# YOCO transformer trunk: feed-forward layers, NSA attention and forgetting attention

A Trainium2 kernel in raw Bass, and a series of changes to it. Each change is traced through the code, then its result is given.

Weights arrive in 166 units through a ring of three `raw` slots; SyncE loads each unit with two DMAs, and from unit 3 on the load of unit u first waits for `s_lo` at u - 2 or more. ScalarE copies a unit into `whi` and raises `s_hi`, VectorE subtracts to get `wlo` and raises `s_lo`, and TensorE multiplies the high and low parts and raises `s_used`. In attention, TensorE computes scores per head pair n, VectorE adds the table and takes the maximum, ScalarE takes the exponential, and TensorE turns the probabilities through the two PSUM banks `tb` and multiplies them with the values. GpSimd builds the bias and decay tables and adds the attention branches. Every order between engines comes from explicit semaphores, such as those that count units, rounds or head pairs.

## The inputs

The reference program's inputs, by name, type and shape:

~~~text
x: float32 [1, 256, 1024]
norm_g: float32 [2, 3, 1024]
ffn_w_in: float32 [2, 2, 1024, 5632]
ffn_w_out: float32 [2, 2, 2816, 1024]
nsa_w_in: float32 [1, 1024, 2608]
nsa_cmp_pos: float32 [1, 2, 32, 64]
nsa_cmp_w1: float32 [1, 2, 2048, 256]
nsa_cmp_w2: float32 [1, 2, 256, 64]
nsa_w_out: float32 [1, 1024, 1024]
rel_bias: float32 [32, 16]
kv_norm_g: float32 [1024]
fox_w_kvf: float32 [1024, 2064]
fox_b_f: float32 [16]
fox_w_q: float32 [1, 1024, 1024]
fox_w_out: float32 [1, 1024, 1024]
final_g: float32 [1024]
~~~

## The kernel

This version passes the check below. Parts that the changes do not touch are left out, as marked.

~~~python
import math
from contextlib import ExitStack
import numpy as np
import concourse.bass as bass
from concourse import mybir
F32 = mybir.dt.float32
F32R = mybir.dt.float32r
BF16 = mybir.dt.bfloat16
ALU = mybir.AluOpType
ACT = mybir.ActivationFunctionType
AX = mybir.AxisListType
P = 128
SEQ, D = 256, 1024
NT = SEQ // P
KT = D // P
H, DH = 16, 64
G = 4
KVD = G * DH
DFF = 2816
FC = 256
NJ = DFF // FC
CMP_BLOCK, CMP_STRIDE, CMP_HIDDEN = 32, 16, 256
NCMP = (SEQ - CMP_BLOCK) // CMP_STRIDE + 1
GN = G * NCMP
HN = 8 * NCMP
NB, MAXD = 32, 128
NG = 3 * H
EPS = 1e-6
NEG = -1e30
SCALE = DH ** -0.5
CW = 512
UNIT = 4 * CW
RING = 3
FFN_UNITS = 3 * NJ
U_FFN0 = 0
U_NSA = U_FFN0 + FFN_UNITS
U_CMP = [U_NSA + 6, U_NSA + 10]
U_NSAQ = [U_NSA + 8, U_NSA + 12]
U_NSA_OUT = U_NSA + 14
U_FFN1 = U_NSA_OUT + 4
U_KV = U_FFN1 + FFN_UNITS
U_FFN2 = U_KV + 8
U_FOXQ = U_FFN2 + FFN_UNITS
U_FOX_OUT = U_FOXQ + 4
U_FFN3 = U_FOX_OUT + 4
U_END = U_FFN3 + FFN_UNITS
U_FFN = [U_FFN0, U_FFN1, U_FFN2, U_FFN3]
TURNS = ["ffn0", "nsa", "ffn1", "kv", "ffn2", "fox", "ffn3"]
GAIN = {"ffn0": 0, "nsa": 1, "ffn1": 2, "ffn2": 3, "fox": 4, "ffn3": 5, "kv": 6}
NORMS = ["ffn0", "nsa", "ffn1", "kv", "fox", "ffn3", "final"]
ADDS = ["ffn0", "nsa", "ffn1", "ffn2", "fox", "ffn3"]
TILE0 = ["nsa", "kv", "fox"]
ADD_BEFORE = {"nsa": "ffn0", "ffn1": "nsa", "kv": "ffn1", "fox": "ffn2", "ffn3": "fox", "final": "ffn3"}
def added(name, t, half):
    before = ADD_BEFORE[name]
    return 4 * ADDS.index(before) + (2 * t + half if before.startswith("ffn") else 2 * half + t) + 1
CMP_PIECES = [(0, 0), (1, 0), (0, 1), (1, 1)]
# ... lines 58 to 65 left out
def yoco_trunk(nc, x, norm_g, ffn_w_in, ffn_w_out, nsa_w_in, nsa_cmp_pos, nsa_cmp_w1, nsa_cmp_w2,
               nsa_w_out, rel_bias, kv_norm_g, fox_w_kvf, fox_b_f, fox_w_q, fox_w_out, final_g, out):
    ctx = ExitStack()
    with ctx:
        def sb(name, shape, dt=F32):
            return ctx.enter_context(nc.sbuf_tensor(name, shape, dt))
        def ps(name):
            return ctx.enter_context(nc.psum_tensor(name, [P, 512], F32))
        def sem(name):
            return ctx.enter_context(nc.semaphore(name))
# ... lines 76 to 256 left out
        scratch_b = nc.dram_tensor("bias_rows_dram", [16, H, 512], F32).ap()
        scratch_c = nc.dram_tensor("neg_c_dram", [H, SEQ], F32).ap()
        block = ctx.enter_context(nc.Block())
        @block.sync
        def _(sp):
            def load(u, halves, number=None):
                if number is not None or u >= RING:
                    sp.wait_ge(s_lo, (u if number is None else number) - RING + 1)
                for dst, src in halves:
                    sp.dma_start(dst, src).then_inc(s_raw[u % RING], 16)
            def ffn_in(f, j, half, u):
                w = ffn_w_in[f // 2, f % 2][half * 512:(half + 1) * 512, :]
# ... lines 269 to 272 left out
            def ffn_out(f, j, u):
                w = ffn_w_out[f // 2, f % 2]
                r = raw[u % RING][:, :].rearrange("p (k n) -> p k n", k=2)
                return [(r[:, k, :], w[bass.ds(j * FC + k * P, P), :]) for k in range(2)]
# ... lines 277 to 320 left out
        def _(pe):
# ... lines 322 to 331 left out
            def three(o, lh, ll, rh, rl, start, stop):
                pe.matmul(o, lh, rh, start=start, stop=False, skip_group_check=True)
                pe.matmul(o, lh, rl, start=False, stop=False, skip_group_check=True)
                return pe.matmul(o, ll, rh, start=False, stop=stop, skip_group_check=True)
# ... lines 336 to 344 left out
            def unit_in(slot, half, banks, need):
                pe.wait_ge(s_lo, need)
                for t in range(NT):
                    mm = rows4(slot, half, t, banks[t][:, :])
                mm.then_inc(s_used, 1)
            def unit(b, c, half, banks):
                u = b + 2 * c + half
                unit_in(u % RING, half, banks, u + 1)
            def first_chunk(b, banks, name):
                for t in range(NT):
                    for half in range(2):
# ... lines 356 to 360 left out
                        else:
                            pe.wait_ge(s_lo, u + 1)
                            mm = rows4(u % RING, half, t, banks[t][:, :])
                        if t == NT - 1:
# ... lines 365 to 369 left out
            def last_chunk(b, banks, following, banks_free=None):
                for t in range(NT):
                    for half in range(2):
                        u = b + half
                        pe.wait_ge(s_lo, u + 1)
                        mm = rows4(u % RING, half, t, banks[t][:, :])
                        if t == NT - 1:
# ... lines 377 to 383 left out
            def out_part(slot, t, k):
                for n in range(2):
                    mm = out_columns(slot, t, k, n)
                return mm
# ... lines 388 to 393 left out
            def out_last(slot, t):
                for n in range(2):
                    out_columns(slot, t, 0, n, True)
                    mm = out_columns(slot, t, 1, n, True)
                    mm.then_inc(s_used if (t, n) == (1, 1) else s_out_bank, 1)
            def copied(n):
                pe.wait_ge(s_nat_a, n)
                pe.wait_ge(s_nat_d, n)
# ... lines 402 to 408 left out
            def ffn(f, following=None):
# ... lines 410 to 420 left out
                with pe.Fori(1, NJ - 1) as j:
                    for half in range(2):
                        u = b + 2 + half
                        unit_in(u % RING, half, inb, 3 * (j - 1) + u + 1)
                    pe.wait_ge(s_lo, 3 * (j - 1) + b + 5)
                    pe.wait_ge(s_glo, j + h0)
                    slot = (b + 4) % RING
# ... lines 428 to 433 left out
                for t in range(NT):
                    for half in range(2):
                        pe.wait_ge(s_lo, u + half + 1)
                        mm = rows4((u + half) % RING, half, t, inb[t][:, :])
                        if t == NT - 1:
# ... lines 439 to 442 left out
                    if t == 0:
                        mm.then_inc(s_in0, 1)
                pe.wait_ge(s_lo, u + 3)
                out_part((u + 2) % RING, 0, 0)
                out_part((u + 2) % RING, 0, 1)
                pe.wait_ge(s_lo, u + 4)
                pe.wait_ge(s_glo, h0 + NJ)
                out_last((u + 3) % RING, 0)
# ... lines 451 to 472 left out
            def kv_round(r, kind, g0):
                round_(r, [lambda t, g=g: kd[:, t, kind, g].rearrange("p u d -> p (u d)")
                           for g in (g0, g0 + 1)])
            def pair_round(r, m, i):
                round_(r, [lambda t, p=p: m[:, t, p * P:(p + 1) * P] for p in (2 * i, 2 * i + 1)])
# ... lines 478 to 494 left out
            def values(n, n_first, v):
# ... lines 496 to 507 left out
                mm.then_inc(s_pv, 1)
            def items(n0, kidx, v, count, before, between):
                for i in range(1, count + 1):
                    if i + 1 < count:
                        scores(n0 + i + 1, kidx(i + 1), (i + 1) % 8)
                    if i in before:
                        before[i]()
                    if i < count:
                        turn_probs(n0 + i, n0)
                    if i >= 2:
                        values(n0 + i - 1, n0, v(i - 1))
                    if i in between:
                        between[i]()
            def turn_o(g, first):
                if g:
                    pe.wait_ge(s_olo, first + g)
                if first:
                    pe.wait_ge(s_on, 16 + 2 * g + 2)
                else:
                    pe.wait_ge(s_oadd, 2 * g + 2)
                for i in range(2):
                    for t in range(NT):
                        p = 2 * g + i
                        mm = pe.transpose(inb[1][:, i * SEQ + t * P:i * SEQ + (t + 1) * P],
                                          xn[:, t, p * P:(p + 1) * P], ident[:, :])
                mm.then_inc(s_ot, 1)
            def project_first(b, first):
                pe.wait_ge(s_lo, b + 1)
                pe.wait_ge(s_olo, first + 2)
                rows4(b % RING, 0, 0, acc[0][:, :])
            def project_out(b, first, following):
                rows4(b % RING, 0, 1, acc[1][:, :]).then_inc(s_used, 1)
                turn_o(3, first)
                pe.wait_ge(s_lo, b + 2)
                pe.wait_ge(s_olo, first + 3)
                rows4((b + 1) % RING, 1, 0, acc[0][:, :], (s_olo, first + 4))
                rows4((b + 1) % RING, 1, 1, acc[1][:, :]).then_inc(s_used, 1)
                last_chunk(b + 2, acc[2:4], following)
            def warm_up(n):
                for _ in range(n):
                    pe.transpose(acc[1][:, 0:P], ident[:, :], ident[:, :])
# ... lines 549 to 580 left out
            def compress(xk, i):
                u = U_CMP[xk] + i
                pe.wait_ge(s_lo, u + 1)
                for k in range(8):
                    c = 8 * i + k
                    col = slice(k * CMP_HIDDEN, (k + 1) * CMP_HIDDEN)
                    win = slice(c * GN, (c + 1) * GN)
                    mm = three(acc[xk][0:GN, 0:CMP_HIDDEN], win_hi[:, win], win_lo[:, win],
                               whi[u % RING][:, col], wlo[u % RING][:, col], c == 0, c == 15)
                mm.then_inc(s_used, 1)
            def turn_hidden(xk):
# ... lines 592 to 615 left out
            turn_hidden(1)
            def rounds_copied(n):
                pe.wait_ge(s_ra, n)
                pe.wait_ge(s_rd, n)
            def nsa_keys(i):
                return i // 2
            def nsa_values(i):
                g = i % 8 // 2
                return lambda k, h: vd[:, k, i // 8, g * DH:(g + 1) * DH]
            def fox_values(i):
                return lambda k, h: vf[:, k, (2 * i + h) * DH:(2 * i + h + 1) * DH]
            def cmp_layer2():
                for c in range(2):
                    pe.matmul(inb[1][:, 0:GN], w2k[:, c].rearrange("p u d -> p (u d)"), hidk[:, c, :],
                              start=c == 0, stop=c == 1)
                for e in range(2):
                    for c in range(2):
                        mm = pe.matmul(inb[1][0:HN, 64 + e * DH:64 + (e + 1) * DH],
                                       hidv_rows[:, c, e * HN:(e + 1) * HN], w2v[:, c, :],
                                       start=c == 0, stop=c == 1)
                mm.then_inc(s_cmp2, 1)
            def cmp_scores():
                pe.wait_ge(s_kcb, 1)
                for p in range(H // 2):
                    if p == H // 4:
                        rounds_copied(12)
                    for t in range(NT):
                        c0 = t * H * NCMP + 2 * p * NCMP
                        mm = pe.matmul(inb[1][:, c0:c0 + 2 * NCMP], qT[:, p, t * P:(t + 1) * P],
                                       kcb[:, p // 2].rearrange("p u n -> p (u n)"), start=True, stop=True)
                mm.then_inc(s_sc, 1)
            def cmp_turn():
                pe.wait_ge(s_cp, 1)
                for t in range(NT):
                    for e in range(2):
                        c0 = (t * H + 8 * e) * NCMP
                        mm = pe.transpose(inb[1][0:HN, (2 * t + e) * P:(2 * t + e + 1) * P],
                                          pc[:, c0:c0 + HN], ident[:, :])
                mm.then_inc(s_cpt, 1)
            def cmp_values(c):
                t, e = CMP_PIECES[c]
                if c == 0:
                    pe.wait_ge(s_cpc, 1)
                else:
                    pe.wait_ge(s_cog, c)
                pe.matmul(inb[1][:, :], pcT[:, 2 * t + e, :], vblk[:, e].rearrange("p h d -> p (h d)"),
                          start=True, stop=True).then_inc(s_co, 1)
            rounds_copied(10)
            scores(0, nsa_keys(0), 0)
            unit(U_NSAQ[1], 0, 1, acc[2:4])
            turn_probs(0, 0)
            pe.wait_ge(s_hidc, 2)
            cmp_layer2()
            copied(5)
            scores(1, nsa_keys(1), 1)
            values(0, 0, nsa_values(0))
            pair_round(10, xn, 2)
            pair_round(11, xn, 3)
            cmp_scores()
            items(0, nsa_keys, nsa_values, 16,
                  {15: lambda: project_first(U_NSA_OUT, 0)},
                  {4: cmp_turn, 6: lambda: cmp_values(0), 7: lambda: cmp_values(1),
                   8: lambda: cmp_values(2), 9: lambda: cmp_values(3), 11: lambda: turn_o(0, 0),
                   13: lambda: turn_o(1, 0), 15: lambda: turn_o(2, 0)})
            project_out(U_NSA_OUT, 0, "ffn1")
            ffn(1, "kv")
            first_chunk(U_KV, inb, "kv")
            pe.wait_ge(s_tailw, 4)
            pe.wait_ge(s_rstd_h, 1)
            for t in range(NT):
                pe.matmul(acc[3][0:H, t * P:(t + 1) * P], rstd_h[:, t, :], ident[:, :], start=True, stop=True)
            tail(H)
            unit(U_KV, 1, 0, acc[0:2])
# ... lines 689 to 702 left out
            def kv_banks_free():
                rounds_copied(16)
                pe.wait_ge(s_cq, 1)
            last_chunk(U_KV + 6, acc[0:2], "ffn2", kv_banks_free)
            ffn(2, "fox")
            first_chunk(U_FOXQ, acc[0:2], "fox")
            unit(U_FOXQ, 1, 0, inb)
            copied(10)
            pair_round(16, xn, 0)
            pair_round(17, xn, 1)
            rounds_copied(17)
            scores(16, 0, 0)
            scores(17, 1, 1)
            unit(U_FOXQ, 1, 1, inb)
            rounds_copied(18)
            turn_probs(16, 16)
            copied(11)
            values(16, 16, fox_values(0))
            pair_round(18, xn, 2)
            pair_round(19, xn, 3)
            items(16, lambda i: i, fox_values, 8,
                  {1: lambda: rounds_copied(20), 7: lambda: project_first(U_FOX_OUT, 4)},
                  {3: lambda: turn_o(0, 4), 5: lambda: turn_o(1, 4), 7: lambda: turn_o(2, 4)})
            project_out(U_FOX_OUT, 4, "ffn3")
            ffn(3)
        @block.scalar
        def _(act):
            def hi(u):
                if u >= U_END:
                    return
                act.wait_ge(s_raw[u % RING], 32 * (u // RING + 1))
                if u >= RING:
                    act.wait_ge(s_used, u - RING + 1)
                act.copy(whi[u % RING][:, :], raw[u % RING][:, :]).then_inc(s_hi, 1)
            def hi_loop(u, j):
                act.wait_ge(s_raw[u % RING], 32 * (j - 1) + 32 * (u // RING + 1))
                act.wait_ge(s_used, 3 * (j - 1) + u - RING + 1)
                act.copy(whi[u % RING][:, :], raw[u % RING][:, :]).then_inc(s_hi, 1)
            def squares(name, t):
                if name == "ffn0":
# ... lines 743 to 747 left out
            def rms(name):
                act.wait_ge(s_sumsq, NT * NORMS.index(name) + NT)
                act.activation(ss[:, NT:2 * NT], ss[:, 0:NT], ACT.Sqrt, bias=epst[:, :],
                               scale=1.0 / D).then_inc(s_rms, 1)
            def normed(name):
                act.wait_ge(s_rstd, NORMS.index(name) + 1)
# ... lines 754 to 761 left out
            def turned(name, t):
                for e in range(2):
                    turned_half(name, t, e)
            def o_hi(g, first):
                act.wait_ge(s_ot, first + g + 1)
                act.copy(thi[:, 2 * g:2 * g + 2, :].rearrange("p k n -> p (k n)"),
                         inb[1][:, :]).then_inc(s_ohi, 1)
            def boundary(name, u):
                squares(name, 0)
                turned(name, 0)
                hi(u)
                squares(name, 1)
                turned(name, 1)
                hi(u + 1)
                rms(name)
                normed(name)
            def silu_tile(t):
                act.activation(sa[:, t, :], inb[t][:, 0:FC], ACT.Silu, scale=rstd[:, t:t + 1]).then_inc(s_silu, 1)
            def silu(used):
                act.wait_ge(s_used, used)
                for t in range(NT):
                    silu_tile(t)
            def hidden_hi(n):
                act.wait_ge(s_gt, n)
                act.copy(ghi[:, :, :].rearrange("p k n -> p (k n)"), tb[0][:, :]).then_inc(s_ghi, 1)
            def hidden_last_hi(n, t):
                act.wait_ge(s_gt, n)
                tok = slice(t * P, (t + 1) * P)
                act.copy(ghi_last[:, :, tok],
                         tb[0][:, :].rearrange("p (k n) -> p k n", k=2)[:, :, tok]).then_inc(s_ghi, 1)
# ... lines 792 to 816 left out
            def chunk_q(bank, c, used):
                act.wait_ge(s_used, used)
                act.mul(xn[:, 0, c * CW:(c + 1) * CW], bank[:, :], rstd_q[:, :]).then_inc(s_nat_a, 1)
            def lower(r, dst):
                act.wait_ge(s_rt, r + 1)
                act.copy(dst, tb[r % 2][0:DH, :]).then_inc(s_ra, 1)
            def q_half(r, i):
                act.wait_ge(s_rt, r + 1)
                act.copy(qT[:, 2 * i, :], tb[r % 2][:, 0:SEQ]).then_inc(s_ra, 1)
            def exps(n):
                act.wait_ge(s_nmax, n + 1)
                for i in range(4):
                    t, h = divmod(i, 2)
                    c0, w = (h * P, P) if t == 0 else (2 * P + h * SEQ, SEQ)
                    act.activation(probs[:, n % 2, c0:c0 + w], probs[:, n % 2, c0:c0 + w], ACT.Exp,
                                   bias=nmx[:, n % 4, i:i + 1],
                                   accum_out=lsum[:, n % 4, i:i + 1]).then_inc(s_exp, 1)
            def pt_copy(n):
                act.wait_ge(s_pt, 2 * n + 1)
                act.copy(pT[:, n % 2, 0, :], tb[0][:, 0:3 * P]).then_inc(s_pta, 1)
            def items(n0, count, between):
                for i in range(1, count):
                    pt_copy(n0 + i)
                    if i + 1 < count:
                        exps(n0 + i + 1)
                    if i in between:
                        between[i]()
# ... lines 844 to 852 left out
            turned_half("ffn0", 0, 0)
            act.wait_ge(s_raw[0], 32)
            act.copy(whi[0][:, 0:UNIT // 2], raw[0][:, 0:UNIT // 2]).then_inc(s_half0, 1)
            act.copy(whi[0][:, UNIT // 2:UNIT], raw[0][:, UNIT // 2:UNIT]).then_inc(s_hi, 1)
            turned_half("ffn0", 0, 1)
            hi(1)
# ... lines 859 to 874 left out
            def kv_copy(bank, kind, a, used):
                act.wait_ge(s_used, used)
                act.mul(kd[:, 0, kind], bank[:, 0:KVD].rearrange("p (g d) -> p g d", d=DH).unsqueeze(2)
                        .broadcast_to([P, G, 2, DH]), rstd[:, 0:1])
                act.mul(vd[:, 0, a, :], bank[:, KVD:2 * KVD], rstd[:, 0:1]).then_inc(s_nat_a, 1)
            def even_tokens(r):
                act.wait_ge(s_rt, r + 1)
                act.copy(k2[0:DH, r // 2, 2 * (r % 2):2 * (r % 2) + 2, :],
                         tb[r % 2][0:DH, :].rearrange("p (g m s) -> p g m s", g=2, s=2)[:, :, :, 0]
                         ).then_inc(s_ra, 1)
            def window_hi(xk):
                act.wait_ge(s_fsum, xk + 1)
                if xk:
                    act.wait_ge(s_used, U_CMP[0] + 2)
                act.copy(win_hi, fsum[:, xk, :]).then_inc(s_fhi, 1)
# ... lines 890 to 942 left out
            hi(U_NSA + 15)
            exps(0)
            chunk_q(acc[2], 1, U_NSA + 14)
            pt_copy(0)
            exps(1)
            q_half(10, 2)
            q_half(11, 3)
            def cmp_exp():
                act.wait_ge(s_csh, 1)
                act.activation(pc, pc, ACT.Exp).then_inc(s_cexp, 1)
            def cmp_copy():
                act.wait_ge(s_cpt, 1)
                act.copy(pcT.rearrange("p c n -> p (c n)"), inb[1][0:HN, :]).then_inc(s_cpc, 1)
            items(0, 16, {2: cmp_exp, 5: cmp_copy, 11: lambda: o_hi(0, 0), 12: lambda: hi(U_NSA_OUT + 2), 13: lambda: o_hi(1, 0),
                          15: lambda: o_hi(2, 0)})
            o_hi(3, 0)
            hi(U_NSA_OUT + 3)
            hi(U_NSA_OUT + 4)
            boundary("ffn1", U_FFN1 + 1)
            ffn(1)
            boundary("kv", U_KV + 1)
            act.copy(gwhi[:, 0:KT * H], fl_w[:, :, :].rearrange("p k n -> p (k n)")).then_inc(s_tailw, 1)
            hi(U_KV + 3)
            act.wait_ge(s_used, U_KV + 2)
            act.mul(kf[:, 0, 0:CW], inb[0][:, :], rstd[:, 0:1]).then_inc(s_nat_a, 1)
            hi(U_KV + 4)
            act.wait_ge(s_fa, 1)
            act.activation(fexp, raux, ACT.Exp).then_inc(s_fexp, 1)
            act.wait_ge(s_fexp, 1)
# ... lines 972 to 985 left out
            act.mul(vf[:, 0, CW:2 * CW], acc[0][:, :], rstd[:, 0:1]).then_inc(s_nat_a, 1)
            turned("ffn2", 0)
            hi(U_KV + 9)
            turned("ffn2", 1)
            hi(U_FFN2 + 2)
            ffn(2)
            boundary("fox", U_FOXQ + 1)
            hi(U_FOXQ + 3)
            chunk_q(acc[0], 0, U_FOXQ + 2)
            hi(U_FOXQ + 4)
            q_half(16, 0)
            q_half(17, 1)
            act.activation(junk[:, 1:2], epst[:, :], ACT.Exp)
            exps(16)
            exps(17)
            hi(U_FOXQ + 5)
            chunk_q(inb[0], 1, U_FOXQ + 4)
            pt_copy(16)
            q_half(18, 2)
            q_half(19, 3)
            items(16, 8, {3: lambda: o_hi(0, 4), 4: lambda: hi(U_FOX_OUT + 2), 5: lambda: o_hi(1, 4),
                          7: lambda: o_hi(2, 4)})
            o_hi(3, 4)
            hi(U_FOX_OUT + 3)
            hi(U_FOX_OUT + 4)
            boundary("ffn3", U_FFN3 + 1)
            ffn(3)
            for t in range(NT):
                act.wait_ge(s_xadd, added("final", t, 0))
                act.activation(squares_out[:, 0:CW], xs[:, t, 0:CW], ACT.Square,
                               accum_out=half_sq[:, t:t + 1]).then_inc(s_fin, 1)
                act.wait_ge(s_fin, 3 * t + 1)
                act.activation(half_sq[:, NT + t:NT + t + 1], half_sq[:, t:t + 1], ACT.Identity,
                               bias=epst[:, :], scale=1.0 / D).then_inc(s_fin, 1)
                act.wait_ge(s_xadd, added("final", t, 1))
                act.activation(squares_out[:, CW:2 * CW], xs[:, t, CW:2 * CW], ACT.Square,
# ... lines 1022 to 1028 left out
        def _(dve):
            steps = [0]
            def step(ins):
                steps[0] += 1
                ins.then_inc(s_step, 1)
                dve.wait_ge(s_step, steps[0])
            def lo(u):
                if u >= U_END:
                    return
                dve.wait_ge(s_hi, u + 1)
                dve.tensor_tensor(wlo[u % RING][:, :], raw[u % RING][:, :],
                                  whi[u % RING][:, :].bitcast(F32), ALU.subtract).then_inc(s_lo, 1)
            def lo_loop(u, j):
                dve.wait_ge(s_hi, 3 * (j - 1) + u + 1)
                dve.tensor_tensor(wlo[u % RING][:, :], raw[u % RING][:, :],
                                  whi[u % RING][:, :].bitcast(F32), ALU.subtract).then_inc(s_lo, 1)
            def root(name):
                dve.wait_ge(s_rms, NORMS.index(name) + 1)
                step(dve.reciprocal(rstd[:, :], ss[:, NT:2 * NT]))
                dve.tensor_scalar(rstd_q[:, :], rstd[:, 0:1], SCALE, None, ALU.mult).then_inc(s_rstd, 1)
            def turned_half(name, t, e):
# ... lines 1050 to 1052 left out
                for k in range(4):
                    g = GAIN[name] * KT + 4 * e + k
                    ins = dve.scalar_tensor_tensor(
                        out=tlo[:, 4 * e + k, tok], in0=bank[:, k * P:(k + 1) * P], scalar=gains[:, g:g + 1],
                        in1=thi[:, 4 * e + k, tok].bitcast(F32), op0=ALU.mult, op1=ALU.subtract)
                ins.then_inc(s_tlo, 1)
            def turned(name, t):
                for e in range(2):
                    turned_half(name, t, e)
            def o_lo(g, first):
                dve.wait_ge(s_ohi, first + g + 1)
                ks = slice(2 * g, 2 * g + 2)
                dve.tensor_tensor(tlo[:, ks, :].rearrange("p k n -> p (k n)"), inb[1][:, :],
                                  thi[:, ks, :].rearrange("p k n -> p (k n)").bitcast(F32),
                                  ALU.subtract).then_inc(s_olo, 1)
            def boundary(name, u, add):
                turned(name, 0)
                add(1)
                lo(u)
                turned(name, 1)
                lo(u + 1)
                root(name)
            def hidden_tile(n, t):
                dve.wait_ge(s_silu, n + 1)
                dve.scalar_tensor_tensor(out=gg[:, t, :], in0=inb[t][:, FC:2 * FC], scalar=rstd[:, t:t + 1],
                                         in1=sa[:, t, :], op0=ALU.mult, op1=ALU.mult).then_inc(s_g, 1)
            def hidden(n):
                for t in range(NT):
                    hidden_tile(n + t, t)
            def hidden_lo(n):
                dve.wait_ge(s_ghi, n)
                dve.tensor_tensor(glo[:, :, :].rearrange("p k n -> p (k n)"), tb[0][:, :],
                                  ghi[:, :, :].rearrange("p k n -> p (k n)").bitcast(F32),
                                  ALU.subtract).then_inc(s_glo, 1)
            def hidden_last_lo(n, t):
                dve.wait_ge(s_ghi, n)
                tok = slice(t * P, (t + 1) * P)
                dve.tensor_tensor(glo_last[:, :, tok], tb[0][:, :].rearrange("p (k n) -> p k n", k=2)[:, :, tok],
                                  ghi_last[:, :, tok].bitcast(F32), ALU.subtract).then_inc(s_glo, 1)
            def ffn(f):
                b, n0, h0 = U_FFN[f], NJ * f, (NJ + 1) * f
# ... lines 1094 to 1120 left out
            def mixer_add(name, b, c, t):
                if c == 1 and t == 0:
                    dve.wait_ge(s_tile0, TILE0.index(name) + 1)
                else:
                    dve.wait_ge(s_used, b + 2 * c + 2)
                xc = xs[:, t, c * CW:(c + 1) * CW]
                dve.tensor_tensor(xc, acc[2 * c + t][:, :], xc, ALU.add).then_inc(s_xadd, 1)
            def chunk_q(bank, c, used):
                dve.wait_ge(s_used, used)
                dve.tensor_scalar(xn[:, 1, c * CW:(c + 1) * CW], bank[:, :], rstd[:, 1:2], SCALE,
                                  ALU.mult, ALU.mult).then_inc(s_nat_d, 1)
            def upper(r, dst):
                dve.wait_ge(s_rt, r + 1)
                dve.tensor_copy(dst, tb[r % 2][DH:P, :]).then_inc(s_rd, 1)
            def q_half(r, i):
                dve.wait_ge(s_rt, r + 1)
                dve.wait_ge(s_ra, r + 1)
                dve.tensor_copy(qT[:, 2 * i + 1, :], tb[r % 2][:, SEQ:2 * SEQ]).then_inc(s_rd, 1)
            def add_max(n, p, table0):
                for i in (2, 3, 0, 1):
                    t, h = divmod(i, 2)
                    if h == 0:
                        dve.wait_ge(s_qk, 2 * n + (1 if t else 2))
                    if t:
                        dst = probs[:, n % 2, 2 * P + h * SEQ:2 * P + (h + 1) * SEQ]
                        src = acc[2 * (n % 2)][:, h * SEQ:(h + 1) * SEQ]
                        tab = bias[:, 2 * p + h, :]
                    else:
                        dst = probs[:, n % 2, h * P:(h + 1) * P]
                        src = acc[2 * (n % 2) + 1][:, h * P:(h + 1) * P]
                        tab = table0(2 * p + h)
                    dve.tensor_tensor_reduce(dst, src, tab, 1.0, -3e38, ALU.add, ALU.max,
                                             mx[:, n % 4, i:i + 1]).then_inc(s_max, 1)
                dve.wait_ge(s_max, 4 * n + 4)
                dve.tensor_scalar(nmx[:, n % 4, :], mx[:, n % 4, :], -1.0, None, ALU.mult).then_inc(s_nmax, 1)
            def pt_copy(n):
                dve.wait_ge(s_pt, 2 * n + 2)
                dve.tensor_copy(pT[:, n % 2, 1, :], tb[1][:, 0:3 * P]).then_inc(s_ptd, 1)
# ... lines 1159 to 1164 left out
                if branch is None:
                    w, dst = linv, onat[:, :, 2 * p:2 * p + 2, :]
                else:
                    g = gate[:, :, :].rearrange("p t (h c) -> p t h c", c=3)[:, :, 2 * p:2 * p + 2, branch]
                    step(dve.tensor_tensor(lw[:, :].rearrange("p (t h) -> p t h", t=2),
                                           linv[:, :].rearrange("p (t h) -> p t h", t=2), g, ALU.mult))
                    w, dst = lw, onat[:, :, 2 * p:2 * p + 2, :] if direct else otmp[:, n % 2]
                    if n >= 10:
                        dve.wait_ge(s_oadd, n - 9)
                dve.tensor_tensor(dst, o, w[:, :].rearrange("p (t h) -> p t h", t=2).unsqueeze(3)
                                  .broadcast_to([P, 2, 2, DH]), ALU.mult).then_inc(s_on, 1)
            def items(n0, count, pair, table0, branch, between):
                for i in range(1, count + 1):
                    if i + 1 < count:
                        add_max(n0 + i + 1, pair(i + 1), table0)
                    if i < count:
                        pt_copy(n0 + i)
                    if i >= 2:
                        output(n0 + i - 1, pair(i - 1), branch(i - 1), i <= 8)
                    if i in between:
                        between[i]()
            dve.wait_ge(s_setup_t, 1)
            dve.tensor_copy(gains[:, :], inb[1][:, 0:56]).then_inc(s_setup, 1)
            dve.wait_ge(s_setup, 1)
            turned_half("ffn0", 0, 0)
            dve.wait_ge(s_half0, 1)
            dve.tensor_tensor(wlo[0][:, 0:UNIT // 2], raw[0][:, 0:UNIT // 2],
                              whi[0][:, 0:UNIT // 2].bitcast(F32), ALU.subtract).then_inc(s_half1, 1)
            dve.wait_ge(s_hi, 1)
            dve.tensor_tensor(wlo[0][:, UNIT // 2:UNIT], raw[0][:, UNIT // 2:UNIT],
                              whi[0][:, UNIT // 2:UNIT].bitcast(F32), ALU.subtract).then_inc(s_lo, 1)
            turned_half("ffn0", 0, 1)
            dve.wait_ge(s_setup_t, 2)
# ... lines 1198 to 1203 left out
            ffn(0)
            boundary("nsa", U_NSA + 1, lambda t: ffn_add(0, t))
            dve.wait_ge(s_tailw, 1)
            dve.tensor_tensor(gwlo[:, 0:KT * NG], gate_w[:, :, :].rearrange("p k n -> p (k n)"),
                              gwhi[:, 0:KT * NG].bitcast(F32), ALU.subtract).then_inc(s_tailw, 1)
            lo(U_NSA + 3)
            dve.wait_ge(s_used, U_NSA + 2)
# ... lines 1211 to 1234 left out
            def window_lo(xk):
                dve.wait_ge(s_fhi, xk + 1)
                dve.wait_ge(s_fsum, xk + 1)
                dve.tensor_tensor(win_lo, fsum[:, xk, :], win_hi.bitcast(F32),
                                  ALU.subtract).then_inc(s_flo, 1)
            odd_tokens(0)
            odd_tokens(1)
# ... lines 1242 to 1278 left out
            def cmp_shift():
# ... lines 1280 to 1283 left out
                dve.tensor_tensor(pcr, pcr, cmx[:, :].unsqueeze(2).broadcast_to([P, NT * H, NCMP]),
                                  ALU.subtract).then_inc(s_csh, 1)
            def cmp_probs():
                dve.wait_ge(s_cexp, 1)
# ... lines 1288 to 1294 left out
                step(dve.tensor_tensor(cw[:, :].rearrange("p (t h) -> p t h", t=NT),
                                       cw[:, :].rearrange("p (t h) -> p t h", t=NT),
                                       gate[:, :, :].rearrange("p t (h c) -> p t h c", c=3)[:, :, :, 0],
                                       ALU.mult))
            def cmp_gated(c):
                t, e = CMP_PIECES[c]
                dve.wait_ge(s_co, c + 1)
                if c:
                    dve.wait_ge(s_cadd, c)
                w = cw[:, t * H + 8 * e:t * H + 8 * e + 8].unsqueeze(2).broadcast_to([P, 8, DH])
                dve.tensor_tensor(ctmp, inb[1][:, :].rearrange("p (h d) -> p h d", h=8), w,
                                  ALU.mult).then_inc(s_cog, 1)
            dve.wait_ge(s_bias, 16 * H)
            add_max(0, 0, lambda h: bias[:, h, P:2 * P])
            lo(U_NSA + 15)
            chunk_q(acc[3], 1, U_NSA + 14)
            pt_copy(0)
            add_max(1, 1, lambda h: bias[:, h, P:2 * P])
            cmp_keys_values()
            output(0, 0, 1, True)
            q_half(10, 2)
            q_half(11, 3)
            items(0, 16, lambda i: i % 8, lambda h: bias[:, h, P:2 * P], lambda i: 1 + i // 8,
                  {1: cmp_shift, 3: cmp_probs, 6: lambda: cmp_gated(0), 7: lambda: cmp_gated(1),
                   8: lambda: cmp_gated(2), 9: lambda: cmp_gated(3), 11: lambda: o_lo(0, 0), 12: lambda: lo(U_NSA_OUT + 2),
                   13: lambda: o_lo(1, 0), 15: lambda: o_lo(2, 0)})
            o_lo(3, 0)
            lo(U_NSA_OUT + 3)
            for t in range(NT):
                mixer_add("nsa", U_NSA_OUT, 0, t)
            lo(U_NSA_OUT + 4)
            mixer_add("nsa", U_NSA_OUT, 1, 0)
            boundary("ffn1", U_FFN1 + 1, lambda t: mixer_add("nsa", U_NSA_OUT, 1, t))
            ffn(1)
            boundary("kv", U_KV + 1, lambda t: ffn_add(1, t))
            dve.wait_ge(s_tailw, 3)
            dve.tensor_tensor(gwlo[:, 0:KT * H], fl_w[:, :, :].rearrange("p k n -> p (k n)"),
                              gwhi[:, 0:KT * H].bitcast(F32), ALU.subtract).then_inc(s_tailw, 1)
            dve.tensor_copy(rstd_h[:, :, :], rstd[:, :].unsqueeze(2).broadcast_to([P, NT, H])).then_inc(s_rstd_h, 1)
            lo(U_KV + 3)
# ... lines 1335 to 1351 left out
            step(dve.tensor_scalar(fcor, fcor, -1.0, None, ALU.add))
            step(dve.tensor_tensor(fcor, fexp, fcor, ALU.subtract))
            step(dve.tensor_tensor(fcor, fcor, frec, ALU.mult))
            step(dve.tensor_tensor(flog, flog, fcor, ALU.add))
            step(dve.tensor_scalar(rfl, rfl, 0.0, None, ALU.min))
            step(dve.tensor_tensor(flog, rfl, flog, ALU.subtract))
            step(dve.memset(fcor, 1.0))
            lo(U_KV + 6)
# ... lines 1360 to 1375 left out
            ffn(2)
            boundary("fox", U_FOXQ + 1, lambda t: ffn_add(2, t))
            lo(U_FOXQ + 3)
            chunk_q(acc[1], 0, U_FOXQ + 2)
            lo(U_FOXQ + 4)
            q_half(16, 0)
            q_half(17, 1)
            dve.wait_ge(s_decay, H // 4)
            add_max(16, 0, lambda h: decay0[:, h, :])
            add_max(17, 1, lambda h: decay0[:, h, :])
            lo(U_FOXQ + 5)
            chunk_q(inb[1], 1, U_FOXQ + 4)
            pt_copy(16)
            output(16, 0, None, True)
            q_half(18, 2)
            q_half(19, 3)
            items(16, 8, lambda i: i, lambda h: decay0[:, h, :], lambda i: None,
                  {3: lambda: o_lo(0, 4), 4: lambda: lo(U_FOX_OUT + 2), 5: lambda: o_lo(1, 4), 7: lambda: o_lo(2, 4)})
            o_lo(3, 4)
            lo(U_FOX_OUT + 3)
            for t in range(NT):
                mixer_add("fox", U_FOX_OUT, 0, t)
            lo(U_FOX_OUT + 4)
            mixer_add("fox", U_FOX_OUT, 1, 0)
            boundary("ffn3", U_FFN3 + 1, lambda t: mixer_add("fox", U_FOX_OUT, 1, t))
            ffn(3)
            dve.wait_ge(s_fg, 16)
            for t in range(NT):
                if t:
                    ffn_add(3, t)
                dve.wait_ge(s_xadd, added("final", t, 1))
                step(dve.tensor_tensor(xn[:, t, :], xs[:, t, :], finalb, ALU.mult))
# ... lines 1408 to 1413 left out
        def _(pool):
            steps = [0]
            def step(ins):
                steps[0] += 1
                ins.then_inc(s_pstep, 1)
                pool.wait_ge(s_pstep, steps[0])
# ... lines 1420 to 1456 left out
                           rows.unsqueeze(1).broadcast_to([H, 16, 512])).then_inc(s_rows_out, 16)
            pool.wait_ge(s_rows_out, 16)
            for h in range(H):
                pool.dma_start(bias[:, h, :], bass.AP(tensor=scratch_b.tensor, offset=h * 512 + P - 1,
                                                      ap=[[H * 512 - 8, 16], [-1, 8], [1, SEQ]])
                               ).then_inc(s_bias, 16)
            pool.wait_ge(s_bias, 16 * H)
            step(pool.memset(biasc, NEG))
            end = CMP_BLOCK - 1
            pool.tensor_copy(biasc[:, 1], bias[:, :, end:end + (NCMP - 1) * CMP_STRIDE + 1:CMP_STRIDE])
            pool.tensor_copy(biasc[:, 0, :, 0:7],
                             bias[:, :, P + end:P + end + 6 * CMP_STRIDE + 1:CMP_STRIDE]).then_inc(s_biasc, 1)
            for c, (t, e) in enumerate(CMP_PIECES):
                pool.wait_ge(s_on, 4 * e + 4)
                pool.wait_ge(s_cog, c + 1)
                o = onat[:, t, 8 * e:8 * e + 8, :]
                pool.tensor_tensor(o, o, ctmp, ALU.add).then_inc(s_cadd, 1)
            pool.wait_ge(s_cadd, len(CMP_PIECES))
            for n in range(8, 16):
                pool.wait_ge(s_on, n + 1)
                o = onat[:, :, 2 * (n % 8):2 * (n % 8) + 2, :]
                pool.tensor_tensor(o, o, otmp[:, n % 2], ALU.add).then_inc(s_oadd, 1)
            pool.wait_ge(s_neg, 1)
            pool.dma_start(scratch_c, raux).then_inc(s_cst, 16)
            pool.wait_ge(s_cst, 16)
            pool.dma_start(bias[:, :, :].rearrange("p h n -> p (h n)"),
                           bass.AP(tensor=scratch_c.tensor, offset=0, ap=[[0, P], [1, H * SEQ]])
                           ).then_inc(s_cb, 16)
            pool.wait_ge(s_cb, 16)
            pool.wait_ge(s_cq, 1)
            cmask_h = cmask[:, :].unsqueeze(1).broadcast_to([P, 4, P])
            for h in range(0, H, 4):
                d0, d1 = decay0[:, h:h + 4, :], bias[:, h:h + 4, :]
                step(pool.tensor_tensor(d0, d1[:, :, 0:P], cmask_h, ALU.add))
                pool.tensor_tensor(d0, d0, cq[:, 0, h:h + 4].unsqueeze(2).broadcast_to([P, 4, P]), ALU.add)
                step(pool.tensor_tensor(d1, d1, cq[:, 1, h:h + 4].unsqueeze(2).broadcast_to([P, 4, SEQ]),
                                        ALU.add))
                pool.tensor_tensor(d1[:, :, P:SEQ], d1[:, :, P:SEQ], cmask_h, ALU.add).then_inc(s_decay, 1)
            pool.wait_ge(s_on, 24)
            pool.dma_start(finalb, final_g.partition_broadcast(P)).then_inc(s_fg, 16)
_INS = ["x", "norm_g", "ffn_w_in", "ffn_w_out", "nsa_w_in", "nsa_cmp_pos", "nsa_cmp_w1", "nsa_cmp_w2",
        "nsa_w_out", "rel_bias", "kv_norm_g", "fox_w_kvf", "fox_b_f", "fox_w_q", "fox_w_out", "final_g"]
def kernel(**inputs):
    import concourse.bacc as bacc
    from concourse.bass_utils import run_bass_kernel_spmd
    nc = bacc.Bacc("TRN2", target_bir_lowering=False, num_devices=1)
    arrays, args = {}, []
    for name in _INS:
        a = np.ascontiguousarray(inputs[name])
        arrays[f"in_{name}"] = a
        args.append(nc.dram_tensor(f"in_{name}", a.shape, mybir.dt.from_np(a.dtype), kind="ExternalInput").ap())
    out = nc.dram_tensor("out", (1, SEQ, D), F32, kind="ExternalOutput").ap()
# ... lines 1509 to 1512 left out
~~~

## The check

Each version is built for the chip and then run in the instruction-level simulator with its race detector on. The run must end, and the outputs must be finite and agree with the reference within bounds. A version can fail by a data race (a PSUM bank conflict among them), a semaphore race, a deadlock, NaN or inf, wrong values, a read of memory that it has not written, or a refusal by the build. The simulator fills memory that was never written with NaN and refuses most reads of bytes that still belong to an earlier tile.

## Change 1, to the kernel above

~~~diff
--- before.py
+++ after.py
@@ -636,10 +636,8 @@
                 mm.then_inc(s_cmp2, 1)
             def cmp_scores():
                 pe.wait_ge(s_kcb, 1)
-                for p in range(H // 2):
-                    if p == H // 4:
-                        rounds_copied(12)
-                    for t in range(NT):
+                for t in range(NT):
+                    for p in range(H // 2):
                         c0 = t * H * NCMP + 2 * p * NCMP
                         mm = pe.matmul(inb[1][:, c0:c0 + 2 * NCMP], qT[:, p, t * P:(t + 1) * P],
                                        kcb[:, p // 2].rearrange("p u n -> p (u n)"), start=True, stop=True)
@@ -673,7 +671,7 @@
             pair_round(11, xn, 3)
             cmp_scores()
             items(0, nsa_keys, nsa_values, 16,
-                  {15: lambda: project_first(U_NSA_OUT, 0)},
+                  {1: lambda: rounds_copied(12), 15: lambda: project_first(U_NSA_OUT, 0)},
                   {4: cmp_turn, 6: lambda: cmp_values(0), 7: lambda: cmp_values(1),
                    8: lambda: cmp_values(2), 9: lambda: cmp_values(3), 11: lambda: turn_o(0, 0),
                    13: lambda: turn_o(1, 0), 15: lambda: turn_o(2, 0)})
@@ -953,9 +951,10 @@
             def cmp_copy():
                 act.wait_ge(s_cpt, 1)
                 act.copy(pcT.rearrange("p c n -> p (c n)"), inb[1][0:HN, :]).then_inc(s_cpc, 1)
-            items(0, 16, {2: cmp_exp, 5: cmp_copy, 11: lambda: o_hi(0, 0), 12: lambda: hi(U_NSA_OUT + 2), 13: lambda: o_hi(1, 0),
+            items(0, 16, {2: cmp_exp, 5: cmp_copy, 11: lambda: o_hi(0, 0), 13: lambda: o_hi(1, 0),
                           15: lambda: o_hi(2, 0)})
             o_hi(3, 0)
+            act.wait_ge(s_hi, U_NSA_OUT + 3)
             hi(U_NSA_OUT + 3)
             hi(U_NSA_OUT + 4)
             boundary("ffn1", U_FFN1 + 1)
@@ -1003,9 +1002,10 @@
             pt_copy(16)
             q_half(18, 2)
             q_half(19, 3)
-            items(16, 8, {3: lambda: o_hi(0, 4), 4: lambda: hi(U_FOX_OUT + 2), 5: lambda: o_hi(1, 4),
+            items(16, 8, {3: lambda: o_hi(0, 4), 5: lambda: o_hi(1, 4),
                           7: lambda: o_hi(2, 4)})
             o_hi(3, 4)
+            act.wait_ge(s_hi, U_FOX_OUT + 3)
             hi(U_FOX_OUT + 3)
             hi(U_FOX_OUT + 4)
             boundary("ffn3", U_FFN3 + 1)
@@ -1316,9 +1316,10 @@
             q_half(11, 3)
             items(0, 16, lambda i: i % 8, lambda h: bias[:, h, P:2 * P], lambda i: 1 + i // 8,
                   {1: cmp_shift, 3: cmp_probs, 6: lambda: cmp_gated(0), 7: lambda: cmp_gated(1),
-                   8: lambda: cmp_gated(2), 9: lambda: cmp_gated(3), 11: lambda: o_lo(0, 0), 12: lambda: lo(U_NSA_OUT + 2),
+                   8: lambda: cmp_gated(2), 9: lambda: cmp_gated(3), 11: lambda: o_lo(0, 0),
                    13: lambda: o_lo(1, 0), 15: lambda: o_lo(2, 0)})
             o_lo(3, 0)
+            dve.wait_ge(s_lo, U_NSA_OUT + 3)
             lo(U_NSA_OUT + 3)
             for t in range(NT):
                 mixer_add("nsa", U_NSA_OUT, 0, t)
@@ -1390,8 +1391,9 @@
             q_half(18, 2)
             q_half(19, 3)
             items(16, 8, lambda i: i, lambda h: decay0[:, h, :], lambda i: None,
-                  {3: lambda: o_lo(0, 4), 4: lambda: lo(U_FOX_OUT + 2), 5: lambda: o_lo(1, 4), 7: lambda: o_lo(2, 4)})
+                  {3: lambda: o_lo(0, 4), 5: lambda: o_lo(1, 4), 7: lambda: o_lo(2, 4)})
             o_lo(3, 4)
+            dve.wait_ge(s_lo, U_FOX_OUT + 3)
             lo(U_FOX_OUT + 3)
             for t in range(NT):
                 mixer_add("fox", U_FOX_OUT, 0, t)
@@ -1466,6 +1468,16 @@
             pool.tensor_copy(biasc[:, 1], bias[:, :, end:end + (NCMP - 1) * CMP_STRIDE + 1:CMP_STRIDE])
             pool.tensor_copy(biasc[:, 0, :, 0:7],
                              bias[:, :, P + end:P + end + 6 * CMP_STRIDE + 1:CMP_STRIDE]).then_inc(s_biasc, 1)
+            def split(u):
+                pool.wait_ge(s_raw[u % RING], 32 * (u // RING + 1))
+                pool.wait_ge(s_used, u - RING + 1)
+                pool.wait_ge(s_hi, u)
+                pool.tensor_copy(whi[u % RING][:, :], raw[u % RING][:, :]).then_inc(s_hi, 1)
+                pool.wait_ge(s_lo, u)
+                pool.wait_ge(s_hi, u + 1)
+                pool.tensor_tensor(wlo[u % RING][:, :], raw[u % RING][:, :],
+                                   whi[u % RING][:, :].bitcast(F32), ALU.subtract).then_inc(s_lo, 1)
+            split(U_NSA_OUT + 2)
             for c, (t, e) in enumerate(CMP_PIECES):
                 pool.wait_ge(s_on, 4 * e + 4)
                 pool.wait_ge(s_cog, c + 1)
@@ -1492,6 +1504,7 @@
                 step(pool.tensor_tensor(d1, d1, cq[:, 1, h:h + 4].unsqueeze(2).broadcast_to([P, 4, SEQ]),
                                         ALU.add))
                 pool.tensor_tensor(d1[:, :, P:SEQ], d1[:, :, P:SEQ], cmask_h, ALU.add).then_inc(s_decay, 1)
+            split(U_FOX_OUT + 2)
             pool.wait_ge(s_on, 24)
             pool.dma_start(finalb, final_g.partition_broadcast(P)).then_inc(s_fg, 16)
 _INS = ["x", "norm_g", "ffn_w_in", "ffn_w_out", "nsa_w_in", "nsa_cmp_pos", "nsa_cmp_w1", "nsa_cmp_w2",
~~~

The change moves the hi and lo split of units U_NSA_OUT + 2 and U_FOX_OUT + 2 to GpSimd, makes t the outer loop of cmp_scores, and moves rounds_copied(12) into items. Two things are to be checked: whether s_hi and s_lo still rise in unit order across the engines, and whether every qT pair that cmp_scores reads has been written by its q_half before that read.

`split` waits `pool.wait_ge(s_hi, u)` before its copy and `pool.wait_ge(s_lo, u)` before its subtract, and raises each semaphore by 1. `hi(U_NSA + 15)` is unit 48 and leaves `s_hi` at 49. GpSimd takes it to 50 for unit 49, and `act.wait_ge(s_hi, U_NSA_OUT + 3)` holds ScalarE at 50 before unit 50. VectorE waits for 50 on `s_lo`. In the fox section the counts are 131 and 132. Both semaphores rise in unit order.

`q_half(10, 2)` writes `qT` pair 4 on ScalarE and pair 5 on VectorE; `q_half(11, 3)` writes pairs 6 and 7. Their copies are increments 11 and 12 of `s_ra` and `s_rd`. Before `cmp_scores()` TensorE has called `rounds_copied(10)`, and the wait on `s_kcb` inside it speaks for `kcb`. `rounds_copied(12)` now runs in step 1 of `items`, behind all 16 matmuls. At t = 0 the fifth matmul, p = 4, reads `qT[:, 4, 0:128]` with increment 11 not yet waited for. ScalarE's write of that pair and this read are unordered, which is a data race.

Verdict: it fails with a data race.

Result: the version failed with a data race.

~~~text
RaceCondition: Single-core race (core 0)
READ(qT) without proper synchronization with prior op WRITE(qT) which is Activation instruction #166, but this READ is only synchronized with Activation instructions through #161.
Prior Instruction I-3624 : ACT TensorCopy wait:S[round_turned]>=11 out=[dt.float32@qT_set+1024:[[2048, 128], [1, 256]]] in=[dt.float32@tb0_set:[[512, 128], [1, 256]]]  update:S[round_copied_act]++1
Current Instruction I-1287 :  PE Matmult out=[dt.float32@inb1_set+120:[[512, 128], [1, 30]]] in=[dt.float32@kcb_set+60:[[120, 128], [1, 30]], dt.float32@qT_set+1024:[[2048, 128], [1, 128]]] start_tensor_calc=True stop_tensor_calc=True tile_size=(128, 128) tile_position=(0, 0) 
~~~

## Change 2, to the kernel above

~~~diff
--- before.py
+++ after.py
@@ -995,17 +995,15 @@
             hi(U_FOXQ + 4)
             q_half(16, 0)
             q_half(17, 1)
+            hi(U_FOXQ + 5)
             act.activation(junk[:, 1:2], epst[:, :], ACT.Exp)
-            exps(16)
-            exps(17)
-            hi(U_FOXQ + 5)
             chunk_q(inb[0], 1, U_FOXQ + 4)
-            pt_copy(16)
             q_half(18, 2)
             q_half(19, 3)
-            items(16, 8, {3: lambda: o_hi(0, 4), 4: lambda: hi(U_FOX_OUT + 2), 5: lambda: o_hi(1, 4),
+            items(16, 8, {3: lambda: o_hi(0, 4), 5: lambda: o_hi(1, 4),
                           7: lambda: o_hi(2, 4)})
             o_hi(3, 4)
+            act.wait_ge(s_hi, U_FOX_OUT + 3)
             hi(U_FOX_OUT + 3)
             hi(U_FOX_OUT + 4)
             boundary("ffn3", U_FFN3 + 1)
@@ -1174,7 +1172,7 @@
                 dve.tensor_tensor(dst, o, w[:, :].rearrange("p (t h) -> p t h", t=2).unsqueeze(3)
                                   .broadcast_to([P, 2, 2, DH]), ALU.mult).then_inc(s_on, 1)
             def items(n0, count, pair, table0, branch, between):
-                for i in range(1, count + 1):
+                for i in range(count + 1):
                     if i + 1 < count:
                         add_max(n0 + i + 1, pair(i + 1), table0)
                     if i < count:
~~~

The change reorders the ScalarE fox section, takes exps(16), exps(17), pt_copy(16) and hi(U_FOX_OUT + 2) out of it, adds a wait on s_hi, and starts VectorE's items at i = 0. Two things are to be checked: whether VectorE issues add_max and pt_copy exactly once for each n, and whether s_exp, s_pta and s_hi still reach every count waited for in the fox section.

VectorE calls `add_max(1, 1, lambda h: bias[:, h, P:2 * P])` before `cmp_keys_values()`. With `for i in range(count + 1):` the nsa call of `items` also runs i = 0, where add_max gets n = 1 again and pt_copy gets n = 0 again. After the first two add_max calls `s_max` is 8. The repeat writes the four columns of `mx[:, 1, :]` anew, on the way to 12, but `dve.wait_ge(s_max, 4 * n + 4)` asks for 8, which already stands. The multiply into `nmx[:, n % 4, :]` reads them unordered. The Trainium skill's page "VectorE: DVE Perf Modes" says the drain does not make such a same-engine read safe; this is a data race.

In the fox section ScalarE's exps cover n = 18 to 23 and pt_copy 17 to 23, so `s_exp` is 8 short and `s_pta` 1 short. `hi(U_FOXQ + 5)` leaves `s_hi` at 131, while `act.wait_ge(s_hi, U_FOX_OUT + 3)` asks for 132. That second fault lies behind the whole nsa pass, so the race on `mx` is met first.

Verdict: it fails with a data race.

Result: the version failed with a data race.

~~~text
RaceCondition: Single-core race (core 0)
READ(mx) without proper synchronization with prior op WRITE(mx) which is DVE instruction #180, but this READ is only synchronized with DVE instructions through #176.
Prior Instruction I-4495 : DVE TENSOR_TENSOR_REDUCE_ADD_MAX wait:S[scores]>=3 out=[dt.float32@work_set+1024:[[3072, 128], [1, 256]], dt.float32@mx_set+6:[[16, 128], [1, 1]]] in=[dt.float32@acc2_set:[[512, 128], [1, 256]], dt.float32@bias_set+512:[[4096, 128], [1, 256]], -300000000000000000000000000000000000000, 1] isa_opcode=174 verify=True op_name=TENSOR_TENSOR_REDUCE_ADD_MAX rd1_en=True subdim=0 shape=CustomDveShape.TTSS imm2=0.0 row=1 perf_max=0 stateful=False 
[cut]
~~~

## Change 3, to the kernel above

~~~diff
--- before.py
+++ after.py
@@ -953,9 +953,10 @@
             def cmp_copy():
                 act.wait_ge(s_cpt, 1)
                 act.copy(pcT.rearrange("p c n -> p (c n)"), inb[1][0:HN, :]).then_inc(s_cpc, 1)
-            items(0, 16, {2: cmp_exp, 5: cmp_copy, 11: lambda: o_hi(0, 0), 12: lambda: hi(U_NSA_OUT + 2), 13: lambda: o_hi(1, 0),
+            items(0, 16, {2: cmp_exp, 5: cmp_copy, 11: lambda: o_hi(0, 0), 13: lambda: o_hi(1, 0),
                           15: lambda: o_hi(2, 0)})
             o_hi(3, 0)
+            act.wait_ge(s_hi, U_NSA_OUT + 3)
             hi(U_NSA_OUT + 3)
             hi(U_NSA_OUT + 4)
             boundary("ffn1", U_FFN1 + 1)
@@ -1003,9 +1004,10 @@
             pt_copy(16)
             q_half(18, 2)
             q_half(19, 3)
-            items(16, 8, {3: lambda: o_hi(0, 4), 4: lambda: hi(U_FOX_OUT + 2), 5: lambda: o_hi(1, 4),
+            items(16, 8, {3: lambda: o_hi(0, 4), 5: lambda: o_hi(1, 4),
                           7: lambda: o_hi(2, 4)})
             o_hi(3, 4)
+            act.wait_ge(s_hi, U_FOX_OUT + 3)
             hi(U_FOX_OUT + 3)
             hi(U_FOX_OUT + 4)
             boundary("ffn3", U_FFN3 + 1)
@@ -1316,9 +1318,10 @@
             q_half(11, 3)
             items(0, 16, lambda i: i % 8, lambda h: bias[:, h, P:2 * P], lambda i: 1 + i // 8,
                   {1: cmp_shift, 3: cmp_probs, 6: lambda: cmp_gated(0), 7: lambda: cmp_gated(1),
-                   8: lambda: cmp_gated(2), 9: lambda: cmp_gated(3), 11: lambda: o_lo(0, 0), 12: lambda: lo(U_NSA_OUT + 2),
+                   8: lambda: cmp_gated(2), 9: lambda: cmp_gated(3), 11: lambda: o_lo(0, 0),
                    13: lambda: o_lo(1, 0), 15: lambda: o_lo(2, 0)})
             o_lo(3, 0)
+            dve.wait_ge(s_lo, U_NSA_OUT + 3)
             lo(U_NSA_OUT + 3)
             for t in range(NT):
                 mixer_add("nsa", U_NSA_OUT, 0, t)
@@ -1390,8 +1393,9 @@
             q_half(18, 2)
             q_half(19, 3)
             items(16, 8, lambda i: i, lambda h: decay0[:, h, :], lambda i: None,
-                  {3: lambda: o_lo(0, 4), 4: lambda: lo(U_FOX_OUT + 2), 5: lambda: o_lo(1, 4), 7: lambda: o_lo(2, 4)})
+                  {3: lambda: o_lo(0, 4), 5: lambda: o_lo(1, 4), 7: lambda: o_lo(2, 4)})
             o_lo(3, 4)
+            dve.wait_ge(s_lo, U_FOX_OUT + 3)
             lo(U_FOX_OUT + 3)
             for t in range(NT):
                 mixer_add("fox", U_FOX_OUT, 0, t)
@@ -1466,6 +1470,16 @@
             pool.tensor_copy(biasc[:, 1], bias[:, :, end:end + (NCMP - 1) * CMP_STRIDE + 1:CMP_STRIDE])
             pool.tensor_copy(biasc[:, 0, :, 0:7],
                              bias[:, :, P + end:P + end + 6 * CMP_STRIDE + 1:CMP_STRIDE]).then_inc(s_biasc, 1)
+            def split(u):
+                pool.wait_ge(s_raw[u % RING], 32 * (u // RING + 1))
+                pool.wait_ge(s_used, u - RING + 1)
+                pool.wait_ge(s_hi, u)
+                pool.tensor_copy(whi[u % RING][:, :], raw[u % RING][:, :]).then_inc(s_hi, 1)
+                pool.wait_ge(s_lo, u)
+                pool.wait_ge(s_hi, u + 1)
+                pool.tensor_tensor(wlo[u % RING][:, :], raw[u % RING][:, :],
+                                   whi[u % RING][:, :].bitcast(F32), ALU.subtract).then_inc(s_lo, 1)
+            split(U_NSA_OUT + 2)
             for c, (t, e) in enumerate(CMP_PIECES):
                 pool.wait_ge(s_on, 4 * e + 4)
                 pool.wait_ge(s_cog, c + 1)
@@ -1492,6 +1506,7 @@
                 step(pool.tensor_tensor(d1, d1, cq[:, 1, h:h + 4].unsqueeze(2).broadcast_to([P, 4, SEQ]),
                                         ALU.add))
                 pool.tensor_tensor(d1[:, :, P:SEQ], d1[:, :, P:SEQ], cmask_h, ALU.add).then_inc(s_decay, 1)
+            split(U_FOX_OUT + 2)
             pool.wait_ge(s_on, 24)
             pool.dma_start(finalb, final_g.partition_broadcast(P)).then_inc(s_fg, 16)
 _INS = ["x", "norm_g", "ffn_w_in", "ffn_w_out", "nsa_w_in", "nsa_cmp_pos", "nsa_cmp_w1", "nsa_cmp_w2",
~~~

The change moves the hi and lo split of units U_NSA_OUT + 2 and U_FOX_OUT + 2 from ScalarE and VectorE to a GpSimd function split, and adds waits on s_hi and s_lo. Two things are to be checked: whether s_hi and s_lo still rise once per unit and in unit order, and whether each split can finish without waiting on work that needs GpSimd's later instructions.

`split` replaces one `hi` and one `lo` call and raises each semaphore once. For unit 49 it waits for 49 on `s_hi`, copies to reach 50, and ScalarE stays at `act.wait_ge(s_hi, U_NSA_OUT + 3)` until 50. VectorE does the same on `s_lo`. For unit 131 the counts are 131 and 132. The Trainium skill's page "GPSIMD Engine Reference" says consecutive Pool instructions are no barrier between its cores; `pool.wait_ge(s_hi, u + 1)` supplies the order between copy and subtract. One increment per unit, in order, holds.

The first split needs `s_used` at 47, from `unit(U_NSAQ[1], 0, 1, acc[2:4])`, and `hi` and `lo` of unit 48. These stand before `items`, where `s_cadd` and `s_oadd`, GpSimd's later increments, are waited for. The second needs `s_used` at 129, from `unit(U_FOXQ, 1, 1, inb)`, and `hi` and `lo` of unit 130. The latter follow add_max(17), which needs `s_decay` at 4, and GpSimd has issued those four increments ahead of the split. Neither wait closes a circle.

Verdict: it passes the check.

Result: the version passed the check.

## Change 4, on top of change 3

~~~diff
--- before.py
+++ after.py
@@ -636,10 +636,8 @@
                 mm.then_inc(s_cmp2, 1)
             def cmp_scores():
                 pe.wait_ge(s_kcb, 1)
-                for p in range(H // 2):
-                    if p == H // 4:
-                        rounds_copied(12)
-                    for t in range(NT):
+                for t in range(NT):
+                    for p in range(H // 2):
                         c0 = t * H * NCMP + 2 * p * NCMP
                         mm = pe.matmul(inb[1][:, c0:c0 + 2 * NCMP], qT[:, p, t * P:(t + 1) * P],
                                        kcb[:, p // 2].rearrange("p u n -> p (u n)"), start=True, stop=True)
~~~

The change makes t the outer and p the inner loop of cmp_scores and takes out its rounds_copied(12) call. Two things are to be checked: whether q_half(10) and q_half(11) have finished reading tb before turn_probs(1) writes it, and whether qT pairs 4 to 7 have been written before the matmuls of cmp_scores read them.

Round r lies in `tb[r % 2]`: `q_half(10, 2)` reads `tb[0]` and `q_half(11, 3)` reads `tb[1]`, and their copies are increments 11 and 12 of `s_ra` and `s_rd`. In the version it starts from, `rounds_copied(12)` inside `cmp_scores` stood ahead of `items` and so ahead of turn_probs(1). The diff takes that wait away. Since `cmp_scores()` precedes `items` on TensorE, its reads of `qT` are met before any write of turn_probs(1).

ScalarE fills pair 4 with `act.copy(qT[:, 2 * i, :], tb[r % 2][:, 0:SEQ])` at i = 2; pairs 5, 6 and 7 come from the other three copies. `pair_round(10, xn, 2)` and `pair_round(11, xn, 3)` fill `tb`, not `qT`. TensorE's earlier call is `rounds_copied(10)`, which covers ten copies, and `pe.wait_ge(s_kcb, 1)` speaks for `kcb`. With t outside, the matmuls at t = 0 run p = 0 to 7. The fifth reads `qT[:, 4, 0:128]` without a wait for increment 11, so it races with ScalarE's write of pair 4.

Verdict: it fails with a data race.

Result: the version failed with a data race.

~~~text
RaceCondition: Single-core race (core 0)
READ(qT) without proper synchronization with prior op WRITE(qT) which is Activation instruction #166, but this READ is only synchronized with Activation instructions through #161.
Prior Instruction I-3622 : ACT TensorCopy wait:S[round_turned]>=11 out=[dt.float32@qT_set+1024:[[2048, 128], [1, 256]]] in=[dt.float32@tb0_set:[[512, 128], [1, 256]]]  update:S[round_copied_act]++1
Current Instruction I-1287 :  PE Matmult out=[dt.float32@inb1_set+120:[[512, 128], [1, 30]]] in=[dt.float32@kcb_set+60:[[120, 128], [1, 30]], dt.float32@qT_set+1024:[[2048, 128], [1, 128]]] start_tensor_calc=True stop_tensor_calc=True tile_size=(128, 128) tile_position=(0, 0) 
~~~
